# Double-buffered staging for the S5 output round trip (take_y, gather_y, y_high, y_low)

A Trainium2 kernel in raw Bass, reviewed for correctness before it was run.

## The reference

~~~python
import math
import jax, jax.numpy as jnp
from jax import lax
import numpy as np
D_MODEL = 2048
BATCH = 1
SEQ = 256
DEPTH = 2
N_MIXERS = 2
PLE_DIM = 256
D_FF = ((8 * D_MODEL // 3 + 255) // 256) * 256
EPS = 1e-6
GM_WIDTH = D_MODEL
GM_CHUNK = 128
GM_HEAD_DIM = 128
GM_HEADS = GM_WIDTH // GM_HEAD_DIM
S5_WIDTH = D_MODEL
S5_GROUP = 16
S5_GROUPS = S5_WIDTH // S5_GROUP
S5_STATE = 64
DT_MIN = 1e-3
DT_MAX = 1e-1
N_A = (DEPTH + 1) // 2
N_B = DEPTH // 2
kernel_name = "hybrid_gmlp_s5_interleaved_trunk"
def _rms_norm(x, g):
    xf = x.astype(jnp.float32)
    y = xf * lax.rsqrt(jnp.mean(xf * xf, axis=-1, keepdims=True) + EPS)
    return (y * g.astype(jnp.float32)).astype(x.dtype)
def _layer_norm(x, g, b):
    xf = x.astype(jnp.float32)
    mu = jnp.mean(xf, axis=-1, keepdims=True)
    xc = xf - mu
    y = xc * lax.rsqrt(jnp.mean(xc * xc, axis=-1, keepdims=True) + EPS)
    return (y * g.astype(jnp.float32) + b.astype(jnp.float32)).astype(x.dtype)
def _gmlp_mixer(h, w_in, ln_g, ln_b, w_s, b_s, w_out):
    bsz, seq, _ = h.shape
    z = jax.nn.gelu(h @ w_in)
    u, v = jnp.split(z, 2, axis=-1)
    v = _layer_norm(v, ln_g, ln_b)
    vc = v.reshape(bsz, seq // GM_CHUNK, GM_CHUNK, GM_HEADS, GM_HEAD_DIM)
    causal = jnp.tril(jnp.ones((GM_CHUNK, GM_CHUNK), dtype=bool))
    w_causal = jnp.where(causal, w_s, jnp.zeros_like(w_s)).astype(v.dtype)
    sv = jnp.einsum('hts,bnshd->bnthd', w_causal, vc) + b_s.T[:, :, None].astype(v.dtype)
    return (u * sv.reshape(bsz, seq, GM_WIDTH)) @ w_out
def _lin_combine(left, right):
    a_l, b_l = left
    a_r, b_r = right
    return a_r * a_l, a_r * b_l + b_r
def _s5_mixer(h, w_in, a_re, a_im, log_dt, b_re, b_im, c_re, c_im, d, w_out):
    f32 = jnp.float32
    bsz, seq, _ = h.shape
    u = (h @ w_in).astype(f32)
    lam = lax.complex(a_re.astype(f32), a_im.astype(f32))
    dt = jnp.exp(log_dt.astype(f32))[:, None]
    lam_bar = jnp.exp(lam * dt)
    b_bar = ((lam_bar - 1.0) / lam)[..., None] * lax.complex(b_re.astype(f32), b_im.astype(f32))
    ug = u.reshape(bsz, seq, S5_GROUPS, S5_GROUP)
    bu = lax.complex(jnp.einsum('blgc,gpc->blgp', ug, jnp.real(b_bar)),
                     jnp.einsum('blgc,gpc->blgp', ug, jnp.imag(b_bar)))
    a = jnp.broadcast_to(lam_bar, (1, seq) + lam_bar.shape)
    _, s = lax.associative_scan(_lin_combine, (a, bu), axis=1)
    y = (jnp.einsum('blgp,gcp->blgc', jnp.real(s), c_re.astype(f32))
         - jnp.einsum('blgp,gcp->blgc', jnp.imag(s), c_im.astype(f32)))
    y = y.reshape(bsz, seq, S5_WIDTH) + d.astype(f32) * u
    g = jax.nn.gelu(y).astype(h.dtype)
    val, gate = jnp.split(g @ w_out, 2, axis=-1)
    return val * jax.nn.sigmoid(gate)
def _swiglu(h, w1, w3, w2):
    return (jax.nn.silu(h @ w1) * (h @ w3)) @ w2
def _normal(k, shape, scale):
    return jax.random.normal(k, shape, jnp.float32) * scale
def setup_inputs(seed: int = 0) -> dict:
    key = jax.random.key(seed)
    ks = jax.random.split(key, 32)
    D = D_MODEL
    x = _normal(ks[0], (BATCH, SEQ, D), 1.0)
    p = _normal(ks[1], (DEPTH, BATCH, SEQ, PLE_DIM), 1.0)
    norm_mix = 1.0 + _normal(ks[2], (DEPTH, D), 0.02)
    norm_ffn = 1.0 + _normal(ks[3], (DEPTH, D), 0.02)
    norm_ple = 1.0 + _normal(ks[4], (DEPTH, D), 0.02)
    norm_final = 1.0 + _normal(ks[5], (D,), 0.02)
    gm_w_in = _normal(ks[6], (N_A, D, 2 * GM_WIDTH), D ** -0.5)
    gm_ln_g = 1.0 + _normal(ks[7], (N_A, GM_WIDTH), 0.02)
    gm_ln_b = _normal(ks[8], (N_A, GM_WIDTH), 0.02)
    gm_w_s = _normal(ks[9], (N_A, GM_HEADS, GM_CHUNK, GM_CHUNK), GM_CHUNK ** -0.5)
    gm_b_s = 1.0 + _normal(ks[10], (N_A, GM_HEADS, GM_CHUNK), 0.02)
    gm_w_out = _normal(ks[11], (N_A, GM_WIDTH, D), GM_WIDTH ** -0.5)
    s5_w_in = _normal(ks[12], (N_B, D, S5_WIDTH), D ** -0.5)
    s5_a_re = -0.5 + _normal(ks[13], (N_B, S5_GROUPS, S5_STATE), 0.01)
    n_idx = jnp.arange(S5_STATE, dtype=jnp.float32)
    s5_a_im = math.pi * n_idx + _normal(ks[14], (N_B, S5_GROUPS, S5_STATE), 0.01)
    s5_log_dt = jax.random.uniform(ks[15], (N_B, S5_GROUPS), jnp.float32,
                                   math.log(DT_MIN), math.log(DT_MAX))
    b_scale = (S5_GROUP ** -0.5) / math.sqrt(2.0)
    s5_b_re = _normal(ks[16], (N_B, S5_GROUPS, S5_STATE, S5_GROUP), b_scale)
    s5_b_im = _normal(ks[17], (N_B, S5_GROUPS, S5_STATE, S5_GROUP), b_scale)
    c_scale = (S5_STATE ** -0.5) / math.sqrt(2.0)
    s5_c_re = _normal(ks[18], (N_B, S5_GROUPS, S5_GROUP, S5_STATE), c_scale)
    s5_c_im = _normal(ks[19], (N_B, S5_GROUPS, S5_GROUP, S5_STATE), c_scale)
    s5_d = _normal(ks[20], (N_B, S5_WIDTH), 1.0)
    s5_w_out = _normal(ks[21], (N_B, S5_WIDTH, 2 * D), S5_WIDTH ** -0.5)
    ffn_w1 = _normal(ks[22], (DEPTH, D, D_FF), D ** -0.5)
    ffn_w3 = _normal(ks[23], (DEPTH, D, D_FF), D ** -0.5)
    ffn_w2 = _normal(ks[24], (DEPTH, D_FF, D), D_FF ** -0.5)
    ple_w_gate = _normal(ks[25], (DEPTH, D, D), D ** -0.5)
    ple_w_proj = _normal(ks[26], (DEPTH, PLE_DIM, D), PLE_DIM ** -0.5)
    return {
        "x": x, "p": p,
        "norm_mix": norm_mix, "norm_ffn": norm_ffn, "norm_ple": norm_ple, "norm_final": norm_final,
        "gm_w_in": gm_w_in, "gm_ln_g": gm_ln_g, "gm_ln_b": gm_ln_b,
        "gm_w_s": gm_w_s, "gm_b_s": gm_b_s, "gm_w_out": gm_w_out,
        "s5_w_in": s5_w_in, "s5_a_re": s5_a_re, "s5_a_im": s5_a_im, "s5_log_dt": s5_log_dt,
        "s5_b_re": s5_b_re, "s5_b_im": s5_b_im, "s5_c_re": s5_c_re, "s5_c_im": s5_c_im,
        "s5_d": s5_d, "s5_w_out": s5_w_out,
        "ffn_w1": ffn_w1, "ffn_w3": ffn_w3, "ffn_w2": ffn_w2,
        "ple_w_gate": ple_w_gate, "ple_w_proj": ple_w_proj,
    }
def reference(x, p, norm_mix, norm_ffn, norm_ple, norm_final,
              gm_w_in, gm_ln_g, gm_ln_b, gm_w_s, gm_b_s, gm_w_out,
              s5_w_in, s5_a_re, s5_a_im, s5_log_dt, s5_b_re, s5_b_im, s5_c_re, s5_c_im,
              s5_d, s5_w_out,
              ffn_w1, ffn_w3, ffn_w2, ple_w_gate, ple_w_proj):
    for i in range(DEPTH):
        j = i // N_MIXERS
        h = _rms_norm(x, norm_mix[i])
        if i % N_MIXERS == 0:
            x = x + _gmlp_mixer(h, gm_w_in[j], gm_ln_g[j], gm_ln_b[j], gm_w_s[j], gm_b_s[j], gm_w_out[j])
        else:
            x = x + _s5_mixer(h, s5_w_in[j], s5_a_re[j], s5_a_im[j], s5_log_dt[j],
                              s5_b_re[j], s5_b_im[j], s5_c_re[j], s5_c_im[j], s5_d[j], s5_w_out[j])
        x = x + _swiglu(_rms_norm(x, norm_ffn[i]), ffn_w1[i], ffn_w3[i], ffn_w2[i])
        gate = jax.nn.sigmoid(_rms_norm(x, norm_ple[i]) @ ple_w_gate[i])
        x = x + gate * (p[i] @ ple_w_proj[i])
    return _rms_norm(x, norm_final)
_drawn_inputs = setup_inputs
def setup_inputs(seed=0):
    import zlib
    import numpy as np
    out = dict(_drawn_inputs(seed))
    spreads = {}
    factors = {'norm_mix': 3.339,
     'norm_ffn': 10.795,
     'norm_ple': 200.0,
     'norm_final': 20.744,
     'gm_ln_g': 26.571,
     'gm_ln_b': 26.836,
     'gm_b_s': 16.971,
     's5_a_re': 64.0,
     's5_a_im': 33.944,
     's5_log_dt': 36.312,
     's5_b_re': 47.936,
     's5_b_im': 47.072,
     's5_c_re': 47.592,
     's5_c_im': 47.248,
     'p': 5.743,
     's5_w_in': 3.991,
     's5_d': 3.992,
     's5_w_out': 3.512,
     'ple_w_gate': 8.0,
     'ple_w_proj': 5.743}
    for name, (base, spread) in spreads.items():
        noise = np.random.default_rng([zlib.crc32(name.encode()), seed]).standard_normal(out[name].shape)
        drawn = base * np.exp(spread * noise) if base else spread * noise
        out[name] = __import__('jax').numpy.asarray(drawn.astype(out[name].dtype))
    for name, factor in factors.items():
        out[name] = (out[name] * factor).astype(out[name].dtype)
    return out
~~~

## The kernel before

This version deadlocked:

~~~text
DeadlockException: Deadlock detected!
simulate(): machine quiescent with 43 timeline(s) still parked — deadlock:
  core 0 I-1170: parked on SemWait { wait: SyncWait { sync_type: semaphore, id: 105, ant_name: Some("lo_ready"), wait_mode: sem_ge_imm, wait_value: Some(424), wait_reg: None }, receive_overhead_ns: 0 }
  core 0 I-15199: parked on DeviceAcquire { device: Engine { engine: PE, component: WAIT_STAGE }, role: OTHER, parts: DeviceParts { mask: 65535, mode: 0 } }
  core 0 I-15199: parked on SemWait { wait: SyncWait { sync_type: semaphore, id: 175, ant_name: Some("uc_ready"), wait_mode: sem_ge_imm, wait_value: Some(6), wait_reg: None }, receive_overhead_ns: 29 }
  core 0 I-15200: parked on DeviceAcquire { device: Engine { engine: PE, component: WAIT_STAGE }, role: OTHER, parts: DeviceParts { mask: 65535, mode: 0 } }
  core 0 I-15201: parked on DeviceAcquire { device: Engine { engine: PE, component: WAIT_STAGE }, role: OTHER, parts: DeviceParts { mask: 65535, mode: 0 } }
  core 0 I-15202: parked on DeviceAcquire { device: Engine { engine: PE, component: WAIT_STAGE }, role: OTHER, parts: DeviceParts { mask: 65535, mode: 0 } }
  core 0 I-15203: parked on DeviceAcquire { device: Engine { engine: PE, component: WAIT_STAGE }, role: OTHER, parts: DeviceParts { mask: 65535, mode: 0 } }
  core 0 I-15204: parked on DeviceAcquire { device: Engine { engine: PE, component: WAIT_STAGE }, role: OTHER, parts: DeviceParts { mask: 65535, mode: 0 } }
[cut]
~~~

Parts that the change does not touch are left out, as marked.

~~~python
import math
from contextlib import ExitStack
import concourse.bass as bass
from concourse import mybir
F32 = mybir.dt.float32
F32R = mybir.dt.float32r
I32 = mybir.dt.int32
ACT = mybir.ActivationFunctionType
ALU = mybir.AluOpType
AX = mybir.AxisListType
P = 128
TOK = 256
D = 2048
KB = D // P
DFF = 5632
NW = 512
QB = NW // P
NT = D // NW
TK = 2
RING = 4
PLE = 256
EPS = 1e-6
HEADS = 16
FA, FB = 6, 5
GROUPS = 128
CH = 16
ST = 64
T = 8
NC = TOK // T
PAIRS = GROUPS // 2
QP = 4
GB = 8
DUOS = KB // 2
DP = 2 * QP
STAGES = [("v", NT, 8), ("us", NT, 8), ("out0", NT, 8),
# ... lines 36 to 38 left out
PROJ_AT = 4
EARLY = [(n, j) for j in range(4) for n in (0, 1)] + [(2, j) for j in range(4)]
# ... lines 41 to 50 left out
ORDER = plan()
TILES = len(ORDER)
INDEX = {key: t for t, key in enumerate(ORDER)}
DEPTH_OF = {name: depth for name, _, depth in STAGES}
# ... lines 55 to 62 left out
COLUMNS = sorted(((end(s, n), s, n) for s, cols, _ in STAGES for n in range(cols)))
ACT_COUNT, Z_COUNT, X_COUNT = {}, {}, {}
# ... lines 65 to 71 left out
BANKS, OWNER = {}, {}
# ... lines 73 to 80 left out
TURN_OF = {key: c for c, key in OWNER.items()}
QUADS = [("x", n, n, 4 * n, 0, None, 4 + 2 * (n % 2)) for n in range(NT)]
# ... lines 83 to 95 left out
FIRST_Q = {}
for i_, q_ in enumerate(QUADS):
    FIRST_Q.setdefault(q_[0], i_)
AFTER = {q_[5]: i_ for i_, q_ in enumerate(QUADS) if q_[5] is not None}
OPERAND = {"v": (0, "x"), "us": (0, "x"), "out0": (16, "us"), "up0a": (0, "out0"), "dn0a": (16, "up0a"),
           "up0b": (0, "out0"), "dn0b": (16, "up0b"), "gate0": (0, "dn0b"), "win": (24, "gate0"), "out1": (0, None),
           "up1a": (24, "out1"), "dn1a": (0, "up1a"), "up1b": (24, "out1"), "dn1b": (0, "up1b"), "gate1": (24, "dn1b")}
RMS = {"v": 0, "us": 0, "up0a": 1, "up0b": 1, "gate0": 2, "win": 3, "up1a": 4, "up1b": 4, "gate1": 5}
BUILD_A = [start("up0a", 2 * b) + 9 for b in range(FA)] + [start("dn0a", n) + 5 for n in range(NT)]
BUILD_A += [start("up0b", 2 * b) + 9 for b in range(FB)] + [start("dn0b") + 5]
BUILD_B = [t + 3 for t in BUILD_A]
CT_AT = [start("out0") + 12 + 4 * r for r in range(4)]
MIX_AT = [start("us", n) + 6 for n in range(NT)]
SET_AT = start("v", 1)
WT_AT = [start("v", 2) + 2, start("v", 2) + 6]
PT1_AT = start("up1a") + 5
W0 = start("win")
UT_AT = [W0 + 8 * n + 8 for n in range(NT)]
INTO_AT = [W0 + 8 * (d // 2) + 14 + d % 2 for d in range(DUOS)]
OUT_AT = [W0 + 8 * (d // 2) + 17 + 2 * (d % 2) for d in range(DUOS - 2)] + [W0 + 42, W0 + 43]
OUT_BANK = [6] * (DUOS - 2) + [4, 4]
YG_AT = [t + 5 for t in OUT_AT]
Y_AT = [t + 8 for t in OUT_AT]
DSET = [0, 1, 2, 0, 1, 0, 1, 0]
# ... lines 120 to 128 left out
def trunk(nc, x, p, norm_mix, norm_ffn, norm_ple, norm_final, gm_w_in, gm_ln_g, gm_ln_b, gm_w_s, gm_b_s,
# ... lines 130 to 132 left out
    with ctx:
        def sem(name):
            return ctx.enter_context(nc.semaphore(name))
        KBYTE = 1024
        ARENA = 207 * KBYTE
        base = (nc.sbuf_base + 63) // 64 * 64
        arena = ctx.enter_context(nc.sbuf_tensor("arena", [P, ARENA // 4], F32))
        top = [base]
        def place(name, shape, dt=F32, at=None):
            size = 4
            for s in shape[1:]:
                size *= s
            if at is None:
                at = top[0]
                top[0] += (size + 31) // 32 * 32
                assert top[0] <= base + ARENA, name
            return nc.alloc_sbuf_tensor_at(name, shape, dt, offset=at)
        X = place("X", [P, 2, D])
        op_at = top[0]
        OP = place("OP", [P, 40, 2 * TOK], F32R)
        RAW = place("RAW", [P, RING, TK * NW])
        WHI = place("WHI", [P, RING, TK * NW], F32R)
        WLO = place("WLO", [P, RING, TK * NW], F32R)
        s_at = top[0]
        S = place("S", [P, 2, NW])
        Z = place("Z", [P, 2, NW])
        pt_at = top[0]
        PT = place("PT", [P, 2, 2 * TOK], F32R)
        IDENT = place("IDENT", [P, P])
        VEC = place("VEC", [P, 8, KB])
        RC = place("RC", [P, 7, 2])
        ROOT = place("ROOT", [P, 2])
        MS = place("MS", [P, 2])
        MSQ = place("MSQ", [P, 2])
        RHO = place("RHO", [P, PAIRS])
        STAT = place("STAT", [P, 2, 4 * 6])
        MV = place("MV", [P, 2, 2])
        LNR = place("LNR", [P, 2, 1])
        EPSB = place("EPSB", [P, 1])
        BSC = place("BSC", [P, HEADS])
        MASKC = place("MASKC", [P, CH])
        HALF = place("HALF", [P, 2])
        f_at = top[0]
        top[0] += 48 * KBYTE + 512
        assert top[0] <= base + ARENA, top[0] - base
        def f_view(name, shape, off, dt=F32):
            size = 4
            for s in shape[1:]:
                size *= s
            assert off * KBYTE + size <= 48 * KBYTE + 512, name
            return place(name, shape, dt, at=f_at + int(off * KBYTE))
        def op_view(name, shape, off, dt=F32):
            return place(name, shape, dt, at=op_at + int(off * KBYTE))
        WN = op_view("WN", [P, HEADS, P], 32)
        NAT = op_view("NAT", [P, P], 40)
        AN = op_view("AN", [PAIRS, 3, P], 41)
        LDN = op_view("LDN", [PAIRS, 2], 43)
        BS = op_view("BS", [HEADS, P], 43.5)
        PN = op_view("PN", [P, 2, PLE], 44)
        IOTA = op_view("IOTA", [P, 3, 32], 46)
        LG = op_view("LG", [P, 2, D], 64)
        V = f_view("V", [P, 2, D], 0)
        WT = f_view("WT", [P, HEADS, P], 16)
        LAMA = f_view("LAMA", [P, 2, PAIRS, T], 24)
        LAMD = f_view("LAMD", [P, 2, PAIRS, T], 28)
        PW = f_view("PW", [P, 18, PAIRS], 32)
        LP = f_view("LP", [P, 2, T + 1, PAIRS], 36.5)
        SCR = f_view("SCR", [P, 4, 4, PAIRS], 41.25)
        FAC = f_view("FAC", [P, 2, PAIRS], 46.5)
        TURN = f_view("TURN", [P, 2, PAIRS], 47)
        SA = f_view("SA", [P, 3, PAIRS], 47.5)
        PI = f_view("PI", [P, PAIRS], 48.25, I32)
        ROT = op_view("ROT", [P, 2, PAIRS, NC], 64)
        CN = f_view("CN", [P, 2, KB, ST], 0)
        CT = f_view("CT", [P, 2, PAIRS, CH], 8)
        RA = f_view("RA", [P, 2, PAIRS // 2, NC // 2], 32)
        RB = f_view("RB", [P, 2, PAIRS // 2, NC // 2], 36)
        ROTP = f_view("ROTP", [P, 5, 2, PAIRS], 42)
        QT = f_view("QT", [P, QP, 2, CH, T], 16)
        DT = f_view("DT", [P, QP, 2, CH, T], 20)
        QS = f_view("QS", [P, QP, 2, P], 32)
        EXP = f_view("EXP", [P, T, CH, T], 36)
        TA = f_view("TA", [P, QP, CH, T], 40)
        TB = f_view("TB", [P, QP, CH, T], 42)
        BBAR = f_view("BBAR", [P, 2, QP, CH], 44)
        BB = f_view("BB", [P, 2, QP, 2 * CH], 44.5)
        DG = f_view("DG", [P, CH, T], 45.5)
        BRAW = f_view("BRAW", [P, 2, QP, CH], 46)
        TQ = [f_view(f"TQ{i}", [P, 2, QP, 2, P], 8 * i) for i in range(2)]
        TD = [f_view(f"TD{i}", [P, 2, QP, 2, P], 16 + 8 * i) for i in range(2)] + [op_view("TD2", [P, 2, QP, 2, P], 8)]
        TKK = [f_view(f"TK{i}", [P, 2, GB, P], 32 + 8 * i) for i in range(2)] + [op_view("TK2", [P, 2, GB, P], 16)]
        TE = [op_view(f"TE{i}", [P, 2, DP, NC], 32 + 2 * i) for i in range(2)]
        CA = op_view("CA", [P, 2, DP * NC], 36)
        CB = op_view("CB", [P, 2, DP * NC], 38)
        CV = op_view("CV", [P, 2, DP * NC], 40)
        SD = [op_view(f"SD{i}", [P, 2, DP, NC], 42 + 2 * i) for i in range(2)]
        RT = [op_view(f"RT{i}", [P, DP, NC], 46 + i) for i in range(2)]
        UC = place("UC", [P, QB, T, NC], at=pt_at)
        UP = [op_view(f"UP{i}", [P, QB, GB, NC], 24 + 4 * i) for i in range(2)]
        YP = place("YP", [P, DP, 2, NC], at=s_at)
        YG = place("YG", [P, 2, T, NC], at=s_at + 2 * KBYTE)
        VAL = f_view("VAL", [P, 2, NW], 0)
        GF = f_view("GF", [P, D], 0)
        ON = f_view("ON", [P, 2, D], 8)
        PS = ctx.enter_context(nc.psum_tensor("PS", [P, 8, NW], F32))
        tabq = nc.dram_tensor("tabq", (KB, P, QP * 2 * P), F32).ap()
        tabd = nc.dram_tensor("tabd", (KB, P, QP * 2 * P), F32).ap()
        tabk = nc.dram_tensor("tabk", (KB, P, T * P), F32).ap()
        tabe = nc.dram_tensor("tabe", (2, P, PAIRS * NC), F32).ap()
        ud = nc.dram_tensor("ud", (NT, QB, P, T * NC), F32).ap()
        yd = nc.dram_tensor("yd", (DUOS, 2 * GB, CH, T, NC), F32).ap()
        raw_in = [sem(f"raw_in{s}") for s in range(RING)]
        hi_ready = sem("hi_ready")
        lo_ready = sem("lo_ready")
        split_used = sem("split_used")
        act_took = sem("act_took")
        z_ready = sem("z_ready")
        x_ready = sem("x_ready")
        turned = sem("turned")
        operand_hi = sem("operand_hi")
        operand_ready = sem("operand_ready")
        x_in = [sem(f"x_in{n}") for n in range(NT)]
        vec_in = sem("vec_in")
        ident_ready = sem("ident_ready")
        vec_turned = sem("vec_turned")
        vec_ready = sem("vec_ready")
        ms_ready = sem("ms_ready")
        root_ready = sem("root_ready")
        rc_ready = sem("rc_ready")
        dve_chain = sem("dve_chain")
        pool_chain = sem("pool_chain")
        s5_in = sem("s5_in")
        p_in = sem("p_in")
        p1_in = sem("p1_in")
        ws_in = sem("ws_in")
        ws_masked = sem("ws_masked")
        ldt_spread = sem("ldt_spread")
        set_done = sem("set_done")
        p_ready = sem("p_ready")
        pt_hi = sem("pt_hi")
        pt_ready = sem("pt_ready")
        p_turned = sem("p_turned")
        wt_done = sem("wt_done")
        wt_ready = sem("wt_ready")
        ln_in = sem("ln_in")
        v_norm = sem("v_norm")
        v_ready = sem("v_ready")
        ln_var = sem("ln_var")
        ln_root = sem("ln_root")
        mixed = sem("mixed")
        angle_ready = sem("angle_ready")
        sine_ready = sem("sine_ready")
        params_ready = sem("params_ready")
        c_in = sem("c_in")
        ct_done = sem("ct_done")
        ct_ready = sem("ct_ready")
        rot_ready = sem("rot_ready")
# ... lines 290 to 315 left out
        yp_ready = sem("yp_ready")
        yd_in = sem("yd_in")
        yg_in = sem("yg_in")
        y_hi = sem("y_hi")
        y_ready = sem("y_ready")
        g_in = sem("g_in")
        xg_ready = sem("xg_ready")
# ... lines 323 to 350 left out
        def _(sp):
# ... lines 352 to 413 left out
            def load_te(d):
                if d >= 2:
                    sp.wait_ge(sd_ready, d - 1)
                sp.dma_start(TE[d % 2][:, :, :, :].rearrange("p r q k -> p r (q k)"),
                             tabe.rearrange("r p n -> p r n")[:, :, DP * NC * d:DP * NC * (d + 1)]).then_inc(te_in[d % 2], 16)
            def load_td(d):
                if set_before(d) is not None:
# ... lines 421 to 478 left out
        def _(pool):
            step = Chain(pool, pool_chain)
            G_ = nc.gpsimd
# ... lines 482 to 579 left out
            def decay(d):
                G_.tensor_copy(RT[d % 2][:, :, 1:NC],
                               RHO[:, DP * d:DP * d + DP].unsqueeze(2).to_broadcast([P, DP, NC - 1])).then_inc(rt_ready, 1)
            pool.wait_ge(split_used, end("dn0b", NT - 1))
            for i in range(2):
# ... lines 585 to 597 left out
        def _(act):
            A_ = nc.scalar
            done = [0]
            def section():
# ... lines 602 to 606 left out
                if t >= RING:
                    act.wait_ge(split_used, t - (RING - 1))
                A_.activation(WHI[:, t % RING, :], RAW[:, t % RING, :], ACT.Copy).then_inc(hi_ready, 1)
            def until(t):
                while done[0] < t + RING - 1:
                    section()
            def high(q):
                _, n, _, block_, row, _, bank = QUADS[q]
                for h in range(2):
                    act.wait_ge(turned, 2 * q + h + 1)
                    if row is None:
                        A_.activation(OP[:, block_ + 2 * h:block_ + 2 * h + 2, 0:TOK],
                                      PS[:, bank + h, :].rearrange("p (k t) -> p k t", t=TOK), ACT.Copy).then_inc(operand_hi, 1)
                    else:
                        for m in range(2):
                            k = 4 * QUADS[q][2] + 2 * h + m
                            last = A_.activation(OP[:, block_ + 2 * h + m, 0:TOK], PS[:, bank + h, TOK * m:TOK * m + TOK],
                                                 ACT.Identity, scale=VEC[:, row, k:k + 1])
                        last.then_inc(operand_hi, 1)
# ... lines 626 to 629 left out
            def take(stage, n, dst, func, scaled=True):
# ... lines 631 to 633 left out
                for th in range(2):
                    if scaled:
                        last = A_.activation(dst(th), acc(stage, n)[:, th, :], func, scale=RC[:, RMS[stage], th:th + 1])
                    else:
                        last = A_.activation(dst(th), acc(stage, n)[:, th, :], func)
                last.then_inc(act_took, 1)
            in_s = lambda th: S[:, th, :]
            in_z = lambda th: Z[:, th, :]
            def root(i):
                act.wait_ge(ms_ready, i + 1)
                A_.activation(ROOT[:, :], MS[:, :], ACT.Sqrt, bias=EPSB[:, 0:1]).then_inc(root_ready, 1)
            rows = 0
            for v in (norm_mix, norm_ffn, norm_ple, norm_final, s5_d):
# ... lines 647 to 649 left out
            act.wait_ge(vec_turned, 1)
            A_.activation(VEC[:, :, :].rearrange("p v k -> p (v k)"), PS[:, 6, 0:P], ACT.Copy).then_inc(vec_ready, 1)
            act.wait_ge(vec_ready, 1)
            high(0)
# ... lines 654 to 662 left out
            for n in range(NT):
                if n == 1:
                    until(SET_AT + 1)
                    act.wait_ge(set_done, 1)
                    A_.activation(SA[:, :, :], PS[:, 6, 0:3 * PAIRS].rearrange("p (v k) -> p v k", v=3), ACT.Copy)
                    A_.activation(BSC[:, :], PS[:, 6, 3 * PAIRS:3 * PAIRS + HEADS], ACT.Copy).then_inc(p_ready, 1)
                    act.wait_ge(p_turned, 1)
                    A_.activation(PT[:, :, 0:TOK], PS[:, 7, :].rearrange("p (k t) -> p k t", t=TOK), ACT.Copy).then_inc(pt_hi, 1)
                if n == 2:
                    for i in range(2):
                        until(WT_AT[i] + 1)
                        act.wait_ge(wt_done, i + 1)
                        A_.activation(WT[:, 8 * i:8 * i + 8, :].rearrange("p (b h) t -> p b (h t)", b=2),
                                      PS[:, 6:8, :], ACT.Copy).then_inc(wt_ready, 1)
                        if i == 0:
                            act.wait_ge(angle_ready, 1)
                            A_.activation(PW[:, 8:10, :], PW[:, 8:10, :], ACT.Sin).then_inc(sine_ready, 1)
                until(end("v", n))
                take("v", n, lambda th: V[:, th, NW * n:NW * n + NW], ACT.Gelu_apprx_tanh)
            for n in range(NT):
                if n == 0:
                    until(end("v", NT - 1) + 1)
                    act.wait_ge(ln_var, 1)
                    A_.activation(LNR[:, :, :], MV[:, :, 1:2], ACT.Sqrt, bias=EPSB[:, 0:1]).then_inc(ln_root, 1)
                else:
                    quad_of("us", n - 1, 1)
# ... lines 689 to 691 left out
            def turn_c(r):
                until(CT_AT[r] + 1)
                act.wait_ge(ct_done, r + 1)
                for ri in range(2):
                    last = A_.activation(CT[:, ri, 4 * QP * r:4 * QP * (r + 1), :].rearrange("p q c -> p (q c)"),
                                         PS[:, 6, 256 * ri:256 * ri + 256], ACT.Copy, scale=(-1.0 if ri else 1.0))
                last.then_inc(ct_ready, 1)
            turned_c = 0
# ... lines 700 to 709 left out
            def tables(b):
                until(BUILD_A[b] + 1)
                act.wait_ge(qt_done, b + 1)
                if b:
                    act.wait_ge(q_out, 16 * b)
                A_.activation(QS[:, :, :, :].rearrange("p (h q) r n -> p h (q r n)", h=2), PS[:, 6:8, :], ACT.Copy).then_inc(qs_ready, 1)
                until(BUILD_B[b] + 1)
                act.wait_ge(taps_done, b + 1)
                if b:
                    act.wait_ge(k_out, 16 * b)
                taps = PS[:, 6, 0:P].rearrange("p (c d) -> p c d", d=T)
                for j in range(T):
                    last = A_.activation(EXP[:, j, :, j:T], taps[:, :, 0:T - j], ACT.Copy)
                last.then_inc(exp_ready, 1)
            def ups(stage, pairs, first_block=None):
                for i in range(pairs):
                    if i:
                        quad_of(stage, i - 1, 1)
                    until(end(stage, 2 * i))
                    take(stage, 2 * i, in_s, ACT.Silu)
                    if first_block is not None:
                        tables(first_block + i)
                    if stage == "up1a" and i == 0:
                        until(PT1_AT + 1)
                quad_of(stage, pairs - 1, 1)
            def downs(stage, i):
                for n in range(NT):
                    quad_of(stage, n, 1)
                until(end(stage, NT - 1) + 4)
                root(i)
            def gates(stage, i, last=True):
                for n in range(NT):
                    until(end(stage, n))
                    take(stage, n, in_s, ACT.Sigmoid)
                    if last:
                        quad_of(stage, n, 2)
                if last:
                    until(end(stage, NT - 1) + 5)
                    root(i)
            ups("up0a", FA, 0)
            for n in range(NT):
                tables(FA + n)
            ups("up0b", FB, FA + NT)
            tables(KB - 1)
            downs("dn0b", 2)
            gates("gate0", 3)
            act.wait_ge(core_ready, 1)
            def store_u(n):
                for h in range(2):
                    act.wait_ge(uc_ready, 2 * n + h + 1)
                    act.dma_start(ud[n, 2 * h:2 * h + 2].rearrange("m p n -> p m n"),
                                  UC[:, 2 * h:2 * h + 2, :, :].rearrange("p m j k -> p m (j k)")).then_inc(ud_in[h], 16)
            def spread_u(n):
                if n >= 2:
                    act.wait_ge(out_of, 2 * n - 2)
                for h in range(2):
                    act.wait_ge(ud_in[h], 16 * (n + 1))
                    act.dma_start(UP[n % 2][:, 2 * h:2 * h + 2, :, :].rearrange("p m g k -> p (m g) k"),
                                  ud[n, 2 * h:2 * h + 2].rearrange("m (g c) (j k) -> (c j) (m g) k", g=GB, j=T)).then_inc(up_in[h], 16)
            def take_y(d):
                act.wait_ge(out_of, d + 1)
                if d:
                    act.wait_ge(yd_in, 16 * d)
                for g in range(2):
                    last = A_.activation(YP[:, :, g, :], PS[:, OUT_BANK[d] + g, 0:DP * NC].rearrange("p (q k) -> p q k", k=NC),
                                         ACT.Gelu_apprx_tanh)
                last.then_inc(yp_ready, 1)
                act.wait_ge(yp_ready, d + 1)
                act.dma_start(yd[d].rearrange("g c i k -> (c i) g k"), YP[:, :, :, :].rearrange("p q g k -> p (q g) k")).then_inc(yd_in, 16)
            def gather_y(d):
                act.wait_ge(yd_in, 16 * (d + 1))
                if d:
                    act.wait_ge(y_ready, d)
                act.dma_start(YG[:, :, :, :].rearrange("p b i k -> p b (i k)"),
                              yd[d].rearrange("(b g) c i k -> (g c) b (i k)", b=2)).then_inc(yg_in, 16)
            def y_high(d):
                act.wait_ge(yg_in, 16 * (d + 1))
                A_.activation(OP[:, 2 * d:2 * d + 2, 0:TOK].rearrange("p b (k i) -> p b k i", i=T),
                              YG[:, :, :, :].rearrange("p b i k -> p b k i"), ACT.Copy).then_inc(y_hi, 1)
            for g in range(5, 62):
                until(W0 + g)
                for n in range(NT):
                    if W0 + g == end("win", n):
                        if n:
                            act.wait_ge(ut_done, 2 * n)
                        take("win", n, in_z, ACT.Copy)
                    if W0 + g == UT_AT[n] + 2:
                        store_u(n)
                    if W0 + g == UT_AT[n] + 4:
                        spread_u(n)
                for d in range(DUOS):
                    if W0 + g == Y_AT[d]:
                        y_high(d)
                    if W0 + g == OUT_AT[d] + 1:
                        take_y(d)
                    if W0 + g == YG_AT[d]:
                        gather_y(d)
                if W0 + g == end("out1", 0):
                    act.wait_ge(in_done, DUOS)
                    take("out1", 0, lambda th: VAL[:, th, :], ACT.Copy, scaled=False)
                if W0 + g == end("out1", 1):
                    take("out1", 1, in_s, ACT.Sigmoid, scaled=False)
                if W0 + g == end("out1", 2):
                    act.wait_ge(z_ready, Z_COUNT["out1", 1])
                    take("out1", 2, lambda th: VAL[:, th, :], ACT.Copy, scaled=False)
            quad_of("out1", 0, 2)
            for n in range(1, NT):
                if n > 1:
                    until(end("out1", 2 * n))
                    take("out1", 2 * n, lambda th: VAL[:, th, :], ACT.Copy, scaled=False)
                until(end("out1", 2 * n + 1))
                take("out1", 2 * n + 1, in_s, ACT.Sigmoid, scaled=False)
                quad_of("out1", n, 2)
            until(end("out1", 2 * NT - 1) + 5)
            root(4)
            until(PT1_AT + 1)
            act.wait_ge(p_turned, 2)
            A_.activation(PT[:, :, 0:TOK], PS[:, 7, :].rearrange("p (k t) -> p k t", t=TOK), ACT.Copy).then_inc(pt_hi, 1)
            ups("up1a", FA)
            ups("up1b", FB)
            downs("dn1b", 5)
            gates("gate1", 6, last=False)
            root(6)
            act.wait_ge(rc_ready, 7)
            act.wait_ge(xg_ready, NT - 1)
            A_.activation(ON[:, 1, 0:3 * NW], ON[:, 1, 0:3 * NW], ACT.Copy, scale=RC[:, 6, 1:2]).then_inc(on_s, 1)
        @block.vector
        def _(dve):
            step = Chain(dve, dve_chain)
            V_ = nc.vector
            done = [0]
            def section():
                t = done[0]
                done[0] += 1
                if t >= TILES:
# ... lines 845 to 934 left out
            W = lambda i: PW[:, i, :]
# ... lines 936 to 1092 left out
                dve.wait_ge(z_ready, Z_COUNT[stage, n])
                c = n // 2 if stage == "out1" else n
                xq = X[:, :, NW * c:NW * c + NW]
                V_.tensor_tensor(xq, xq, Z[:, :, :], ALU.add).then_inc(x_ready, 1)
                section()
                dve.wait_ge(x_ready, X_COUNT[stage, n])
                stats(c, X)
            def gates(stage, i):
                for n in range(NT):
                    until(end(stage, n))
                    gated(stage, n, PS[:, 6:8, :])
                    quad_of(stage, n, 2)
                moments()
                until(end(stage, NT - 1) + 7)
                reciprocal(i)
            ups("up0a", FA)
            for n in range(NT):
                add_acc("dn0a", n)
            ups("up0b", FB)
            residuals("dn0b", 2)
            gates("gate0", 3)
            def u_chunks(n):
                for h in range(2):
                    dve.wait_ge(ut_done, 2 * n + h + 1)
                    if n:
                        dve.wait_ge(ud_in[h], 16 * n)
                    V_.tensor_copy(UC[:, 2 * h:2 * h + 2, :, :], PS[:, 6 + h, :].rearrange("p (m k j) -> p m j k", m=2, j=T)
                                   ).then_inc(uc_ready, 1)
            def scan(d):
                flat = lambda x_: x_.rearrange("p q k -> p (q k)")
                cos, sin = flat(TE[d % 2][:, 0, :, :]), flat(TE[d % 2][:, 1, :, :])
                both = lambda x_: x_.unsqueeze(1).to_broadcast([P, 2, DP * NC])
                inc = PS[:, 4 + d % 2, :].rearrange("p (r n) -> p r n", r=2)
                dve.wait_ge(te_in[d % 2], 16 * (d // 2 + 1))
                dve.wait_ge(in_done, d + 1)
                V_.tensor_tensor(CA[:, :, :], inc, both(cos), ALU.mult)
                V_.tensor_tensor(CB[:, :, :], inc, both(sin), ALU.mult).then_inc(inc_free, 1)
                dve.wait_ge(inc_free, d + 1)
                V_.tensor_tensor(CV[:, 0, :], CA[:, 0, :], CB[:, 1, :], ALU.add)
                step(V_.tensor_tensor(CV[:, 1, :], CA[:, 1, :], CB[:, 0, :], ALU.subtract))
                dve.wait_ge(rt_ready, d + 1)
                for ri in range(2):
                    last = V_.tensor_tensor_scan(CB[:, ri, :], flat(RT[d % 2][:, :, :]), CV[:, ri, :], 0.0, ALU.mult, ALU.add)
                last.then_inc(rt_used, 1)
                dve.wait_ge(rt_used, d + 1)
                V_.tensor_tensor(CV[:, :, :], CB[:, :, :], both(cos), ALU.mult)
                step(V_.tensor_tensor(CA[:, :, :], CB[:, :, :], both(sin), ALU.mult))
                if d >= 2:
                    dve.wait_ge(out_of, d - 1)
                part = lambda x_, ri: x_[:, ri, :].rearrange("p (q k) -> p q k", k=NC)[:, :, 0:NC - 1]
                V_.tensor_tensor(SD[d % 2][:, 0, :, 1:NC], part(CV, 0), part(CA, 1), ALU.subtract)
                V_.tensor_tensor(SD[d % 2][:, 1, :, 1:NC], part(CV, 1), part(CA, 0), ALU.add).then_inc(sd_ready, 1)
                dve.wait_ge(sd_ready, d + 1)
            def y_low(d):
                dve.wait_ge(y_hi, d + 1)
                V_.tensor_tensor(OP[:, 2 * d:2 * d + 2, TOK:2 * TOK].rearrange("p b (k i) -> p b k i", i=T),
                                 YG[:, :, :, :].rearrange("p b i k -> p b k i"),
                                 OP[:, 2 * d:2 * d + 2, 0:TOK].bitcast(F32).rearrange("p b (k i) -> p b k i", i=T),
                                 ALU.subtract).then_inc(y_ready, 1)
            dve.wait_ge(core_ready, 1)
            for g in range(7, 62):
                until(W0 + g)
                for n in range(NT):
                    if W0 + g == UT_AT[n] + 1:
                        u_chunks(n)
                for d in range(DUOS):
                    if W0 + g == INTO_AT[d] + 1:
                        scan(d)
                    if W0 + g == Y_AT[d] + 1:
                        y_low(d)
                if W0 + g == end("out1", 1):
                    gated("out1", 1, VAL[:, :, :])
            quad_of("out1", 0, 2)
            for n in range(1, NT):
                until(end("out1", 2 * n + 1))
                gated("out1", 2 * n + 1, VAL[:, :, :])
                quad_of("out1", n, 2)
            moments()
            until(end("out1", 2 * NT - 1) + 7)
            reciprocal(4)
            until(PT1_AT + 2)
            dve.wait_ge(pt_hi, 2)
            V_.tensor_tensor(PT[:, :, TOK:2 * TOK], PS[:, 7, :].rearrange("p (k t) -> p k t", t=TOK),
                             PT[:, :, 0:TOK].bitcast(F32), ALU.subtract).then_inc(pt_ready, 1)
            ups("up1a", FA)
            for n in range(NT):
                add_acc("dn1a", n)
            ups("up1b", FB)
            residuals("dn1b", 5)
            for n in range(NT):
                until(end("gate1", n))
                gated("gate1", n, PS[:, 6:8, :])
            moments()
            reciprocal(6)
            dve.wait_ge(rc_ready, 7)
            dve.wait_ge(xg_ready, NT - 1)
            V_.tensor_scalar(ON[:, 0, 0:3 * NW], ON[:, 0, 0:3 * NW], RC[:, 6, 0:1], None, ALU.mult).then_inc(on_v, 1)
            f = slice(3 * NW, D)
            for th in range(2):
                last = V_.scalar_tensor_tensor(ON[:, th, f], X[:, th, f], RC[:, 6, th:th + 1], GF[:, f], ALU.mult, ALU.mult)
            last.then_inc(on_v, 1)
        @block.tensor
        def _(pe):
            T_ = nc.tensor
            def tile(t, dst, block_, first, last_one):
                slot = t % RING
                pe.wait_ge(lo_ready, t + 1)
                for kk in range(TK):
                    f = slice(NW * kk, NW * kk + NW)
                    for th in range(2):
                        hi = OP_of(block_ + kk)[:, P * th:P * th + P]
                        lo = OP_of(block_ + kk)[:, TOK + P * th:TOK + P * th + P]
                        begin, finish = first and kk == 0, last_one and kk == TK - 1
# ... lines 1206 to 1211 left out
            def turn(q):
# ... lines 1213 to 1227 left out
                for m in range(QB):
                    for th in range(2):
                        src = Z[:, th, P * m:P * m + P] if row is None else X[:, th, NW * i + P * m:NW * i + P * m + P]
                        at = TOK * (m % 2) + P * th
                        last = T_.transpose(PS[:, bank + m // 2, at:at + P], src, IDENT[:, :])
                    if m % 2:
                        last.then_inc(turned, 1)
# ... lines 1235 to 1252 left out
            def turn_p(layer):
# ... lines 1254 to 1256 left out
                for f in range(2):
                    for th in range(2):
                        at = TOK * f + P * th
                        last = T_.transpose(PS[:, 7, at:at + P], PN[:, th, P * f:P * f + P], IDENT[:, :])
                last.then_inc(p_turned, 1)
            def turn_ws(i):
# ... lines 1263 to 1282 left out
            def turn_c(r):
# ... lines 1284 to 1288 left out
                for ri in range(2):
                    for i in range(4):
                        for g in range(2):
                            at = 4 * QP * CH * ri + QP * CH * i
                            last = T_.matmul(PS[ST * g:ST * g + ST, 6, at:at + QP * CH], CN[:, ri, 4 * r + i, :],
                                             IDENT[:, :].rearrange("p (q g c) -> p q g c", g=2, c=CH)[:, :, g, :],
                                             start=True, stop=True)
# ... lines 1296 to 1380 left out
            def turn_u(n):
# ... lines 1382 to 1386 left out
                for m in range(QB):
                    for th in range(2):
                        at = TOK * (m % 2) + P * th
                        last = T_.transpose(PS[:, 6 + m // 2, at:at + P], Z[:, th, P * m:P * m + P], IDENT[:, :])
                    if m % 2:
                        last.then_inc(ut_done, 1)
            def into_states(d):
# ... lines 1394 to 1398 left out
                for bl in range(2):
                    for q in range(QP):
                        for ri in range(2):
                            for g in range(2):
                                at = DP * NC * ri + NC * (QP * bl + q)
                                last = T_.matmul(PS[ST * g:ST * g + ST, 4 + i, at:at + NC], TQ[i][:, bl, q, ri, ST * g:ST * g + ST],
                                                 UP[n % 2][:, 2 * i + bl, 2 * q + g, :], start=True, stop=True)
                last.then_inc(in_done, 1)
            def out_of_states(d):
# ... lines 1408 to 1412 left out
                pe.wait_ge(uc_ready, 2 * min(n + 2, NT))
                if OUT_BANK[d] == 4:
                    pe.wait_ge(inc_free, DUOS)
                bank = OUT_BANK[d]
                for bl in range(2):
                    for q in range(QP):
                        for g in range(2):
                            at = NC * (QP * bl + q)
                            T_.matmul(PS[:, bank + g, at:at + NC], TKK[tab][:, bl, 2 * q + g, :], UP[n % 2][:, 2 * i + bl, 2 * q + g, :],
                                      start=(at == 0), stop=False, skip_group_check=True)
                for bl in range(2):
                    for q in range(QP):
                        for ri in range(2):
                            for g in range(2):
                                at = NC * (QP * bl + q)
                                half = slice(ST * g, ST * g + ST)
                                last = T_.matmul(PS[:, bank + g, at:at + NC], TD[tab][half, bl, q, ri, :], SD[i][half, ri, QP * bl + q, :],
                                                 start=False, stop=(ri == 1), skip_group_check=True)
                last.then_inc(out_of, 1)
            for t in range(W0, INDEX["out1", 2, 7] + 1):
# ... lines 1433 to 1439 left out
                if n == 0 and stage == "out1":
                    pe.wait_ge(y_ready, j + 1)
                tile(t, acc(stage, n), OPERAND[stage][0] + TK * j, j == 0, j == 7)
                if t in AFTER:
# ... lines 1444 to 1464 left out
INPUTS = ["x", "p", "norm_mix", "norm_ffn", "norm_ple", "norm_final", "gm_w_in", "gm_ln_g", "gm_ln_b", "gm_w_s", "gm_b_s",
          "gm_w_out", "s5_w_in", "s5_a_re", "s5_a_im", "s5_log_dt", "s5_b_re", "s5_b_im", "s5_c_re", "s5_c_im", "s5_d",
          "s5_w_out", "ffn_w1", "ffn_w3", "ffn_w2", "ple_w_gate", "ple_w_proj"]
def kernel(**inputs):
# ... lines 1469 to 1473 left out
    for name in INPUTS:
        a = np.ascontiguousarray(inputs[name])
        arrays[f"in_{name}"] = a
        args.append(nc.dram_tensor(f"in_{name}", a.shape, mybir.dt.from_np(a.dtype), kind="ExternalInput").ap())
    args.append(nc.dram_tensor("out", (1, TOK, D), F32, kind="ExternalOutput").ap())
# ... lines 1479 to 1481 left out
~~~

## The change

The S5 output goes from PSUM through a Gelu into SBUF, out to the DRAM scratch `yd`, and back in the channel layout that the out1 matmuls need. The earlier version kept one staging tile for each direction, and the gather of one duo could not be issued until the previous duo had been split into high and low parts. This version splits the 4 KB of `S` into two slots by duo parity. Each slot serves first as `YP` and then as `YG`, and a slot is reused once `y_ready` shows that duo d-2 is finished, so two duos can be in the round trip together.

~~~diff
--- before.py
+++ after.py
@@ -228,10 +228,10 @@
         SD = [op_view(f"SD{i}", [P, 2, DP, NC], 42 + 2 * i) for i in range(2)]
         RT = [op_view(f"RT{i}", [P, DP, NC], 46 + i) for i in range(2)]
         UC = place("UC", [P, QB, T, NC], at=pt_at)
         UP = [op_view(f"UP{i}", [P, QB, GB, NC], 24 + 4 * i) for i in range(2)]
-        YP = place("YP", [P, DP, 2, NC], at=s_at)
-        YG = place("YG", [P, 2, T, NC], at=s_at + 2 * KBYTE)
+        YP = [place(f"YP{i}", [P, DP, 2, NC], at=s_at + 2 * KBYTE * i) for i in range(2)]
+        YG = [place(f"YG{i}", [P, 2, T, NC], at=s_at + 2 * KBYTE * i) for i in range(2)]
         VAL = f_view("VAL", [P, 2, NW], 0)
         GF = f_view("GF", [P, D], 0)
         ON = f_view("ON", [P, 2, D], 8)
         PS = ctx.enter_context(nc.psum_tensor("PS", [P, 8, NW], F32))
@@ -767,26 +767,24 @@
                     act.dma_start(UP[n % 2][:, 2 * h:2 * h + 2, :, :].rearrange("p m g k -> p (m g) k"),
                                   ud[n, 2 * h:2 * h + 2].rearrange("m (g c) (j k) -> (c j) (m g) k", g=GB, j=T)).then_inc(up_in[h], 16)
             def take_y(d):
                 act.wait_ge(out_of, d + 1)
-                if d:
-                    act.wait_ge(yd_in, 16 * d)
+                if d >= 2:
+                    act.wait_ge(y_ready, d - 1)
                 for g in range(2):
-                    last = A_.activation(YP[:, :, g, :], PS[:, OUT_BANK[d] + g, 0:DP * NC].rearrange("p (q k) -> p q k", k=NC),
+                    last = A_.activation(YP[d % 2][:, :, g, :], PS[:, OUT_BANK[d] + g, 0:DP * NC].rearrange("p (q k) -> p q k", k=NC),
                                          ACT.Gelu_apprx_tanh)
                 last.then_inc(yp_ready, 1)
                 act.wait_ge(yp_ready, d + 1)
-                act.dma_start(yd[d].rearrange("g c i k -> (c i) g k"), YP[:, :, :, :].rearrange("p q g k -> p (q g) k")).then_inc(yd_in, 16)
+                act.dma_start(yd[d].rearrange("g c i k -> (c i) g k"), YP[d % 2][:, :, :, :].rearrange("p q g k -> p (q g) k")).then_inc(yd_in, 16)
             def gather_y(d):
                 act.wait_ge(yd_in, 16 * (d + 1))
-                if d:
-                    act.wait_ge(y_ready, d)
-                act.dma_start(YG[:, :, :, :].rearrange("p b i k -> p b (i k)"),
+                act.dma_start(YG[d % 2][:, :, :, :].rearrange("p b i k -> p b (i k)"),
                               yd[d].rearrange("(b g) c i k -> (g c) b (i k)", b=2)).then_inc(yg_in, 16)
             def y_high(d):
                 act.wait_ge(yg_in, 16 * (d + 1))
                 A_.activation(OP[:, 2 * d:2 * d + 2, 0:TOK].rearrange("p b (k i) -> p b k i", i=T),
-                              YG[:, :, :, :].rearrange("p b i k -> p b k i"), ACT.Copy).then_inc(y_hi, 1)
+                              YG[d % 2][:, :, :, :].rearrange("p b i k -> p b k i"), ACT.Copy).then_inc(y_hi, 1)
             for g in range(5, 62):
                 until(W0 + g)
                 for n in range(NT):
                     if W0 + g == end("win", n):
@@ -1145,9 +1143,9 @@
                 dve.wait_ge(sd_ready, d + 1)
             def y_low(d):
                 dve.wait_ge(y_hi, d + 1)
                 V_.tensor_tensor(OP[:, 2 * d:2 * d + 2, TOK:2 * TOK].rearrange("p b (k i) -> p b k i", i=T),
-                                 YG[:, :, :, :].rearrange("p b i k -> p b k i"),
+                                 YG[d % 2][:, :, :, :].rearrange("p b i k -> p b k i"),
                                  OP[:, 2 * d:2 * d + 2, 0:TOK].bitcast(F32).rearrange("p b (k i) -> p b k i", i=T),
                                  ALU.subtract).then_inc(y_ready, 1)
             dve.wait_ge(core_ready, 1)
             for g in range(7, 62):
~~~

## The check

The check is the build for the chip, then a run in the instruction-level simulator with its race detector on. The run must end, and the outputs must be finite and agree with the reference within bounds. The ways it can end:

A. it passes
B. a data race: two accesses to the same memory (SBUF, PSUM or DRAM) that nothing orders, a PSUM bank conflict among them
C. a semaphore race: a wait that different increments can meet, or an increment or clear that is not ordered with a wait and can change what the wait sees
D. deadlock or hang: instructions wait on each other for ever, whether the build finds the cycle, the simulator stops, or the run times out
E. NaN or inf turns up in an output or on the way
F. wrong values: finite, but they differ from the reference by more than the check allows
G. a read of memory that was never written or still holds another tile's data, or an access out of bounds
H. the build refuses the kernel: no space, an operand or instruction that the hardware rules do not allow, or a check of the builder such as low-precision accumulation
I. the chip stops the program with an error

## The review, before the run

**The old hang.** The parked `lo_ready` ≥ 424 fits ACT stopped at g = 24 if `win` starts at tile 396: 396 + 24 + RING - 1 = 423 sections done. `YG_AT` is 22, 24, 30, 32, 38, 40, 47, 48 and `Y_AT` is 25, 27, 33, 35, 41, 43, 50, 51. At g = 24 `gather_y(1)` waited for `y_ready` ≥ 1, which needs `y_high(0)` at g = 25 on the same engine. The new code drops that wait, so this cycle is gone.

**New waits, deadlock.** `take_y(d)` runs at g = 18, 20, 26, 28, 34, 36, 43, 44 and now waits for `y_ready` ≥ d-1 from d = 2.
- d=2 at 26 needs `y_low(0)` (DVE 26) and `y_high(0)` (ACT 25).
- d=3 at 28 needs `y_low(1)` (DVE 28) and `y_high(1)` (ACT 27).
- d=4 at 34 needs DVE 34 and ACT 33. d=5 at 36 needs DVE 36 and ACT 35.
- d=6 at 43 needs DVE 42 and ACT 41. d=7 at 44 needs DVE 44 and ACT 43.

DVE's sections at g need only ACT's `until(W0 + g)`, which precedes ACT's actions at that g. No cycle found. PE's `uc_ready` ≥ 6 is met by `u_chunks(2)` at DVE 25, which is now reachable. The order of late out1 tiles is hidden, so some doubt remains there.

**Slots.** `YP` is 8·2·32·4 = 2 KB and `YG` is 2·8·32·4 = 2 KB, so two slots fill `S` exactly and do not reach `Z`. `YP[i]` and `YG[i]` are the same bytes. `take_y(d)` overwriting `YG[d%2]` is ordered by `y_ready` ≥ d-1, since `y_low(d-2)` is the last reader. The later Sigmoid into `S` for out1 column 1 should follow PE tiles that waited for `y_ready` = 8. Safe.

**OP overlays.** `y_high(2)` writes blocks 4–5, where `TD2` lay, and `y_high(6)` and `y_high(7)` write over `UP`. Each follows the `out_of` count through `take_y`. Safe.

**PSUM banks.** `OUT_BANK` and the ACT evacuation are unchanged. Safe as far as shown.

**Semaphore `yd_in`: the least trusted place.** The old `take_y` held `act.wait_ge(yd_in, 16 * d)`, which kept one store in flight. The slot-reuse wait has replaced it, and d = 1 has no such wait at all. ACT's trace is now:
- g=18: store 0 issued, `yd_in` += 16.
- g=20: store 1 issued, `yd_in` += 16, with nothing having waited for store 0.
- g=22: `gather_y(0)` runs `act.wait_ge(yd_in, 16 * (d + 1))`, that is ≥ 16.

Both stores may be outstanding at that wait. Store 1 alone, or a mixture of the two stores' engine increments, can bring the count to 16. The Trainium skill's "DMA: Bandwidth & Descriptors" page says that two in-flight DMAs sharing a semaphore allow exactly this, and that one queue does not order completions. `gather_y(0)` could then read `yd[0]` before it landed.

The pattern repeats for stores 2 and 3 (g = 26, 28; wait ≥ 48 at 30), for 4 and 5, and for 6 and 7. Stores 1 and 2 are ordered, because `gather_y(1)` waits for 32 at g = 24.

**Semaphore `yg_in`.** The same flaw appears. Gathers 0 and 1 are issued at g = 22 and 24, and `y_high(0)` waits for `yg_in` ≥ 16 at g = 25. The removed `y_ready` wait used to keep one gather in flight. Elsewhere the kernel splits such semaphores by slot (`raw_in[s]`, `te_in[d % 2]`) or by half (`ud_in[h]`, `up_in[h]`), but these two stayed single.

**Totals.** The totals still agree: 8 × 16 on each DMA semaphore, 8 on `y_ready`, `y_hi` and `yp_ready`. The fault is in which increments may satisfy a wait, not in the sum. Timing will probably deliver store 0 first, so values alone might look right, but a detector working from ordering should object.

**Numerics and shapes.** Only the index `d % 2` is added. Views and dtypes are as before.

Chances: A 5%, B 10%, C 72%, D 6%, E 1%, F 3%, G 1%, H 1%, I 1%.

Forecast: C

## The result

The version failed with a semaphore race.

~~~text
SemaphoreRace: Activation (I-4447) waits for semaphore $185 yd_in >= 16, which can be met by Activation (I-4424) (incremented it to 16) and also by Activation (I-4439) (incremented it to 32): on hardware the wait may pass after either.
~~~

## The repair

A later version passed the same check. Against the failing version:

~~~diff
--- before.py
+++ after.py
@@ -308,20 +308,20 @@
         ut_done = sem("ut_done")
         uc_ready = sem("uc_ready")
         ud_in = [sem(f"ud_in{h}") for h in range(2)]
         up_in = [sem(f"up_in{d}") for d in range(2)]
         in_done = sem("in_done")
         inc_free = sem("inc_free")
         sd_ready = sem("sd_ready")
         out_of = sem("out_of")
         yp_ready = sem("yp_ready")
-        yd_in = sem("yd_in")
-        yg_in = sem("yg_in")
+        yd_in = [sem(f"yd_in{i}") for i in range(2)]
+        yg_in = [sem(f"yg_in{i}") for i in range(2)]
         y_hi = sem("y_hi")
         y_ready = sem("y_ready")
         g_in = sem("g_in")
         xg_ready = sem("xg_ready")
         on_v = sem("on_v")
         on_s = sem("on_s")
         out_done = sem("out_done")
         block = ctx.enter_context(nc.Block())
         def acc(stage, n):
@@ -769,25 +769,25 @@
             def take_y(d):
                 act.wait_ge(out_of, d + 1)
                 if d >= 2:
                     act.wait_ge(y_ready, d - 1)
                 for g in range(2):
                     last = A_.activation(YP[d % 2][:, :, g, :], PS[:, OUT_BANK[d] + g, 0:DP * NC].rearrange("p (q k) -> p q k", k=NC),
                                          ACT.Gelu_apprx_tanh)
                 last.then_inc(yp_ready, 1)
                 act.wait_ge(yp_ready, d + 1)
-                act.dma_start(yd[d].rearrange("g c i k -> (c i) g k"), YP[d % 2][:, :, :, :].rearrange("p q g k -> p (q g) k")).then_inc(yd_in, 16)
+                act.dma_start(yd[d].rearrange("g c i k -> (c i) g k"), YP[d % 2][:, :, :, :].rearrange("p q g k -> p (q g) k")).then_inc(yd_in[d % 2], 16)
             def gather_y(d):
-                act.wait_ge(yd_in, 16 * (d + 1))
+                act.wait_ge(yd_in[d % 2], 16 * (d // 2 + 1))
                 act.dma_start(YG[d % 2][:, :, :, :].rearrange("p b i k -> p b (i k)"),
-                              yd[d].rearrange("(b g) c i k -> (g c) b (i k)", b=2)).then_inc(yg_in, 16)
+                              yd[d].rearrange("(b g) c i k -> (g c) b (i k)", b=2)).then_inc(yg_in[d % 2], 16)
             def y_high(d):
-                act.wait_ge(yg_in, 16 * (d + 1))
+                act.wait_ge(yg_in[d % 2], 16 * (d // 2 + 1))
                 A_.activation(OP[:, 2 * d:2 * d + 2, 0:TOK].rearrange("p b (k i) -> p b k i", i=T),
                               YG[d % 2][:, :, :, :].rearrange("p b i k -> p b k i"), ACT.Copy).then_inc(y_hi, 1)
             for g in range(5, 62):
                 until(W0 + g)
                 for n in range(NT):
                     if W0 + g == end("win", n):
                         if n:
                             act.wait_ge(ut_done, 2 * n)
                         take("win", n, in_z, ACT.Copy)
~~~

## Why

**The fault.** The change gave the round trip two slots but left one semaphore for each DMA direction. The old `take_y` held `if d:` / `act.wait_ge(yd_in, 16 * d)`. That line looked like slot protection, but it also kept store d from being issued before store d-1 had landed. Its replacement, `if d >= 2:` / `act.wait_ge(y_ready, d - 1)`, protects the slot and says nothing about the previous store.

**Order of events.** `take_y(d)` runs at `OUT_AT[d] + 1` and `gather_y(d)` at `YG_AT[d]`, which is `OUT_AT[d]` plus 5. Relative to `W0`, the ACT engine does this:
- g = 18: `take_y(0)` issues store 0, which adds 16 to `yd_in`.
- g = 20: `take_y(1)` issues store 1, which adds 16 more. Nothing since g = 18 has waited on `yd_in`.
- g = 22: `gather_y(0)` runs `act.wait_ge(yd_in, 16 * (d + 1))`, that is `yd_in` >= 16.

Both stores may be outstanding at g = 22. Only `take_y` increments `yd_in`, and only `gather_y(0)` waits for 16. So I-4447 is that wait, and the increments to 16 and to 32, I-4424 and I-4439, are by count those of stores 0 and 1. In the simulated order store 0 came first, but either store can bring the count to 16.

If store 1 meets the wait, gather 0 may read `yd[0]` before it is written.

**The same shape in `yg_in`.** The change also removed `act.wait_ge(y_ready, d)` from `gather_y`. Gathers 0 and 1 are now issued at g = 22 and 24, before `y_high(0)` waits for `yg_in` >= 16 at g = 25. The run's message names only `yd_in`. A version with only `yd_in` split is not run.

**The repair.** It declares `yd_in = [sem(f"yd_in{i}") for i in range(2)]` and the same for `yg_in`. It moves both increments to index `d % 2`, and it recounts both waits as `16 * (d // 2 + 1)`. All of its changed lines belong to this. The `yd_in` lines remove the reported race, and the `yg_in` lines remove its twin.

This is a cure, because each semaphore now has at most one transfer outstanding at every wait:
- Stores 0 and 2 share `yd_in[0]`. Store 2 is issued at g = 26, after the same engine passed `gather_y(0)`'s wait at g = 22. The later stores of each parity follow likewise.
- Gathers 0 and 2 share `yg_in[0]`. Gather 2 is issued at g = 30, after `y_high(0)`'s wait at g = 25. The last such pair is gather 5, waited for at g = 43, and gather 7, issued at g = 48.

Each semaphore takes four increments of 16. The last waits, at d = 6 and d = 7, ask for 64, so the totals agree.

**The old deadlock.** The repair keeps the `y_ready` waits of the failing version, and the repaired version passed. Those waits therefore do not bring the hang back.

**Not settled.** The run does not show whether the failing version would have produced wrong values, nor whether the detector would have reported `yg_in` next.

## On a chip

It would be a real hazard on a chip, though it depends on timing. The Trainium skill's page "DMA: Bandwidth & Descriptors" says that two in-flight DMAs sharing a semaphore can satisfy a wait with the later one's engine completions, and reports stale data seen on trn2 from this. That this kernel could read a stale `yd[0]` follows from the code and is not run.

## The review in hindsight

The review was right in cause and letter. The deciding step was to read the removed `act.wait_ge(yd_in, 16 * d)` for everything it had ordered, and not only for the slot it guarded. It then listed the ACT engine's actions at g = 18, 20 and 22 and asked which stores could be outstanding at the wait for 16. It named that very wait, and found `yg_in` as the second case, which the repair also splits. Comparing with `te_in[d % 2]` and `up_in[h]` gave it the form of the repair as well.

It did not let the matching totals reassure it: it said the fault lay in which increments may meet a wait.

One small gap is in the overlay check. It mentions `TD2` and `UP` but not `TK2`, which occupies OP blocks 8 to 11 and is overwritten by `y_high(4)` and `y_high(5)`. `DSET` uses set 2 only for d = 2, and `take_y(2)` has already waited for that duo's `out_of`, so the place is safe as far as the printed lines show (the line that sets `tab` is left out), and the forecast is unaffected.

## What to carry to other kernels

When a single buffer becomes two slots and transfers of both can be outstanding on one DMA semaphore at a wait that asks for less than all of them together, split the DMA semaphores that count its transfers as well, and recount each wait per slot. Before removing a wait, list everything it orders: a line that guards a buffer may also be the only thing keeping one transfer in flight per semaphore. At each DMA wait, ask which issued transfers can still be outstanding on that semaphore; if more than one can, and the wait asks for less than all of them together, a matching final total does not make the wait safe.
